# A change to a kernel

A Trainium2 kernel in Tile for eight cores. Each change is traced through the code before it is run; then its result is given, and at the end why.

## The inputs

From the reference program:

~~~python
D_MODEL = 2048
BATCH = 1
SEQ = 256
DEPTH = 1
N_META = 16
CHUNK = 64
MIX_WIDTH = D_MODEL
GLA_WIDTH = MIX_WIDTH // 2
POOL_WIDTH = MIX_WIDTH - GLA_WIDTH
GLA_HEADS = 4
GLA_DV = GLA_WIDTH // GLA_HEADS
GLA_DK = GLA_DV // 2
GLA_KW = GLA_HEADS * GLA_DK
GATE_RANK = 16
GATE_TAU = 16.0
POOL_WINDOWS = (2, 4, 8, 16)
POOL_GROUPS = len(POOL_WINDOWS)
POOL_GC = POOL_WIDTH // POOL_GROUPS
D_FF = 4 * D_MODEL
EPS = 1e-6
SPLIT_POINTS = (
    GLA_KW,
    2 * GLA_KW,
    2 * GLA_KW + GLA_WIDTH,
    2 * GLA_KW + 2 * GLA_WIDTH,
    2 * GLA_KW + 2 * GLA_WIDTH + GATE_RANK,
)
D_IN = 2 * GLA_KW + 2 * GLA_WIDTH + GATE_RANK + POOL_WIDTH
kernel_name = "hybrid_gla_multiscale_pool_meta"
_drawn_inputs = setup_float32
def setup_float32(seed: int = 0) -> dict:
    key = jax.random.key(0)
    ks = jax.random.split(key, 16)
    f32 = jnp.float32
    nrm = lambda k, shape, s: jax.random.normal(k, shape, f32) * s
    return {
        "x": nrm(ks[0], (BATCH, SEQ, D_MODEL), 1.0),
        "meta_tokens": nrm(ks[1], (N_META, D_MODEL), 1.0),
        "norm1_w": 1.0 + nrm(ks[2], (DEPTH, D_MODEL), 0.02),
        "w_in": nrm(ks[3], (DEPTH, D_MODEL, D_IN), D_MODEL ** -0.5),
        "gate_w2": nrm(ks[4], (DEPTH, GATE_RANK, GLA_KW), GATE_RANK ** -0.5),
        "gate_b": nrm(ks[5], (DEPTH, GLA_KW), 0.1),
        "gla_norm_w": 1.0 + nrm(ks[6], (DEPTH, GLA_DV), 0.02),
        "pool_w": nrm(ks[7], (DEPTH, POOL_GROUPS, POOL_GC, POOL_GC), POOL_GC ** -0.5),
        "pool_scale": 1.0 + nrm(ks[8], (DEPTH, POOL_WIDTH), 0.1),
        "w_out": nrm(ks[9], (DEPTH, MIX_WIDTH, D_MODEL), MIX_WIDTH ** -0.5),
        "norm2_w": 1.0 + nrm(ks[10], (DEPTH, D_MODEL), 0.02),
        "mlp_w1": nrm(ks[11], (DEPTH, D_MODEL, D_FF), D_MODEL ** -0.5),
        "mlp_w2": nrm(ks[12], (DEPTH, D_FF, D_MODEL), D_FF ** -0.5),
        "final_norm_w": 1.0 + nrm(ks[13], (D_MODEL,), 0.02),
    }
def setup_float32(seed=0):
    import zlib
    import numpy as np
    out = dict(_drawn_inputs(seed))
    spreads = {}
    factors = {'norm1_w': 3.012,
     'gate_b': 3.486,
     'gla_norm_w': 20.308,
     'norm2_w': 10.806,
     'final_norm_w': 21.343,
     'pool_scale': 3.202}
    for name, (base, spread) in spreads.items():
        noise = np.random.default_rng([zlib.crc32(name.encode()), seed]).standard_normal(out[name].shape)
        drawn = base * np.exp(spread * noise) if base else spread * noise
        out[name] = __import__('jax').numpy.asarray(drawn.astype(out[name].dtype))
    for name, factor in factors.items():
        out[name] = (out[name] * factor).astype(out[name].dtype)
    return out
def setup_inputs():
    return {k: jnp.asarray(v).astype(jnp.bfloat16) for k, v in setup_float32(0).items()}
~~~

## The kernel

This version passes the check below.

~~~python
import math
import ml_dtypes
import numpy as np
from concourse import mybir, bass
F32 = mybir.dt.float32
BF = mybir.dt.bfloat16
I32 = mybir.dt.int32
ALU = mybir.AluOpType
ACTF = mybir.ActivationFunctionType
AX = mybir.AxisListType
GROUPS = [list(range(8))]
EPS = 1e-6
D = 2048
KT = 16
def input_shard_spec():
    ax = ("core_a", "core_b", "hbm")
    head = ("core_a", "core_b")
    return {
        "gate_w2": (None, None, head),
        "gate_b": (None, head),
        "gla_norm_w": (None, "hbm"),
        "pool_w": (None, head, "hbm", None),
        "pool_scale": (None, head),
        "w_out": (None, None, ax),
        "norm2_w": (None, ax),
        "mlp_w1": (None, None, ax),
        "mlp_w2": (None, ax, None),
        "final_norm_w": (ax,),
    }
def _tables():
    ident = np.eye(128, dtype=np.float32)
    causal = (np.arange(128)[:, None] <= np.arange(128)[None, :]).astype(np.float32)
    sel8 = np.zeros((128, 16), np.float32)
    for p in range(128):
        sel8[p, p // 8] = 1.0
    common = np.concatenate([ident, causal, sel8], axis=1)
    per = np.zeros((8, 128, 258), np.float32)
    per16 = np.zeros((8, 16, 128), np.float32)
    for pid in range(8):
        w = (2, 4, 8, 16)[pid // 2]
        cur = np.zeros((128, 128), np.float32)
        prev = np.zeros((128, 128), np.float32)
        for t in range(128):
            for u in range(t - w + 1, t + 1):
                if u >= 0:
                    cur[u, t] += 1.0 / w
                else:
                    prev[128 + u, t] += 1.0 / w
            cur[t, t] -= 1.0
        per[pid, :, 0:128] = cur
        per[pid, :, 128:256] = prev
        per[pid, :, 256 + pid // 4] = 1.0
        per16[pid] = prev[112:128]
    return common.astype(ml_dtypes.bfloat16), per.astype(ml_dtypes.bfloat16), per16.astype(ml_dtypes.bfloat16)
def kernel(tc, ins, outs):
    nc = tc.nc
    x, meta, w_in = ins["x"], ins["meta_tokens"], ins["w_in"]
    out = outs[0]
    common_np, per_np, per16_np = _tables()
    c_tab = nc.inline_tensor(common_np, name="common_table")
    p_tab = nc.inline_tensor(per_np, name="core_table")
    p16_tab = nc.inline_tensor(per16_np, name="meta_table")
    from contextlib import ExitStack
    with ExitStack() as es:
        W = es.enter_context(tc.sbuf_pool(name="w", bufs=1))
        psT = es.enter_context(tc.psum_pool(name="psT", bufs=4))
        psA = es.enter_context(tc.psum_pool(name="psA", bufs=4))
        def sb(shape, dt, name, tag=None):
            return W.tile(shape, dt, name=name, tag=tag or name)
        def ptf(shape, name):
            return psT.tile(shape, F32, name=name, tag="T")
        def pt(shape, dt, name):
            return psT.tile(shape, dt, name=name, tag="T")
        def pa(shape, name):
            return psA.tile(shape, F32, name=name, tag="A")
        PIECES = [[(0, 64), (64, 64), (128, 64), (192, 64)], [(0, 64), (64, 64), (128, 64), (192, 32), (224, 32)]]
        C0 = 192
        NR = [144, 128]
        COL = [0, 144]
        poolG = [sb([128, 8, 256], BF, f"poolG{b}") for b in range(2)]
        glaG = [sb([128, 8, 130], BF, f"glaG{b}") for b in range(2)]
        hG = [sb([128, 8, 258], BF, f"hG{b}") for b in range(2)]
        rG = [[sb([128, 8, n], BF, f"rG{b}_{j}") for j, (_, n) in enumerate(PIECES[b])] for b in range(2)]
        fG = [[sb([128, 8, C0], BF, f"fGa{b}"), sb([128, 8, 260 - C0], BF, f"fGb{b}")] for b in range(2)]
        pP = [sb([128, 16, NR[b]], BF, f"pP{b}") for b in range(2)]
        rA = [sb([128, 8, NR[b]], BF, f"rA{b}") for b in range(2)]
        rB = [sb([128, 8, NR[b]], BF, f"rB{b}") for b in range(2)]
        shared = [t[:] for t in rA + rB + poolG + glaG + hG + rG[0] + rG[1] + fG[0] + fG[1]]
        cc = es.enter_context(tc.collective(replica_groups=GROUPS, shared_outs=shared, sems=24))
        es.enter_context(tc.manual_schedule())
        sems = list(cc.sems)
        def gather(dst, src):
            s = sems.pop()
            inc = cc.remote_dma_broadcast_einops(dst[:].bitcast(I32), src[:].bitcast(I32), remote_sem=s, repeat="R p f -> S p R f")
            cc.wait_inc(s, inc, acquire=[dst[:]])
        def a2a(dst, src):
            s = sems.pop()
            inc = cc.remote_dma_broadcast_einops(dst[:], src, remote_sem=s, rearrange="R p S c -> S p R c")
            cc.wait_inc(s, inc, acquire=[dst[:]])
        AHEAD = 4
        stream = []
        hold = {}
        def paced(out_, in_):
            d = nc.sync.dma_start(out=out_, in_=in_)
            if len(stream) in hold:
                tc.add_manual_dep(d.ins, hold[len(stream)].ins.name,
                                  mybir.DependencyInfo(mybir.DependencyClass.Sync, mybir.DependencyReason.DATA), reason="exchange first")
            if len(stream) >= AHEAD:
                tc.add_manual_dep(d.ins, stream[-AHEAD].ins.name,
                                  mybir.DependencyInfo(mybir.DependencyClass.Sync, mybir.DependencyReason.DATA), reason="pace")
            stream.append(d)
        ctab = sb([128, 272], BF, "ctab")
        xb = [sb([128, D], BF, f"x{b}") for b in range(2)]
        xm = sb([16, D], BF, "xm")
        xm8 = sb([128, 256], BF, "xm8")
        n1r = sb([16, 128], BF, "n1r")
        wg = sb([128, KT, 16], BF, "wg")
        win = sb([128, KT, 512], BF, "win")
        gw2 = sb([16, 128], BF, "gw2")
        gbr = sb([1, 128], BF, "gbr")
        vecs = sb([5, 128], BF, "vecs")
        ptab = sb([128, 258], BF, "ptab")
        tprev16 = sb([16, 128], BF, "ptab16")
        pw = sb([128, 256], BF, "pw")
        wv = w_in[0].rearrange("(k p) c -> p k c", p=128)
        nc.scalar.dma_start(out=ctab[:], in_=c_tab[:, :])
        for hf in range(2):
            nc.sync.dma_start(out=xb[0][:, hf * 1024:hf * 1024 + 1024], in_=x[0, 0:128, hf * 1024:hf * 1024 + 1024])
        nc.scalar.dma_start(out=n1r[:], in_=ins["norm1_w"][0, :].rearrange("(k p) -> k p", p=128))
        nc.scalar.dma_start(out=xm[:], in_=meta[:, :])
        nc.scalar.preload_act_table_set("natural_log_exp_and_others")
        pid = nc.sync.partition_id()
        col = pid * 512 + (pid + 2) // 8 * 16
        def load_win(k0, k1):
            nc.sync.dma_start(out=win[:, k0:k1, :], in_=wv[:, k0:k1, bass.ds(col, 512)])
        load_win(0, 3)
        load_win(3, 6)
        nc.sync.dma_start(out=xm8[:], in_=meta[:, :].rearrange("r (c f) -> (r c) f", f=256))
        nc.sync.dma_start(out=wg[:], in_=wv[:, :, 3072:3088])
        load_win(6, 9)
        nc.sync.dma_start(out=gw2[:], in_=ins["gate_w2"][0, :, :])
        nc.sync.dma_start(out=gbr[:], in_=ins["gate_b"][:, :])
        load_win(9, 12)
        load_win(12, 14)
        load_win(14, 16)
        nc.sync.dma_start(out=ptab[:], in_=p_tab[bass.ds(pid, 1), :, :].rearrange("a p c -> p (a c)"))
        nc.sync.dma_start(out=tprev16[:], in_=p16_tab[bass.ds(pid, 1), :, :].rearrange("a p c -> p (a c)"))
        nc.sync.dma_start(out=vecs[0:1, :], in_=ins["gla_norm_w"][:, :])
        nc.sync.dma_start(out=vecs[1:3, :], in_=ins["pool_scale"][0, :].rearrange("(a p) -> a p", p=128))
        nc.sync.dma_start(out=vecs[3:5, :], in_=ins["norm2_w"][0, :].rearrange("(a p) -> a p", p=128))
        for hf in range(2):
            nc.sync.dma_start(out=xb[1][:, hf * 1024:hf * 1024 + 1024], in_=x[0, 128:256, hf * 1024:hf * 1024 + 1024])
        nc.sync.dma_start(out=pw[:], in_=ins["pool_w"][0, 0, :, :])
        wo = sb([128, 16, 256], BF, "wo")
        wov = ins["w_out"][0].rearrange("(k p) c -> p k c", p=128)
        xr = sb([128, 2, 256], BF, "xr")
        fnw = sb([128, 256], BF, "fnw")
        fnws = sb([128, 256], F32, "fnws")
        w1 = [sb([128, KT, 256], BF, f"w1_{i}") for i in range(4)]
        w1v = ins["mlp_w1"][0].rearrange("(k p) c -> p k c", p=128)
        w2 = [sb([128, 2, D], BF, f"w2_{i}") for i in range(2)]
        w2v = ins["mlp_w2"][0].rearrange("(m p) c -> p m c", p=128)
        def load_w2(i, dst):
            for m in range(2):
                for c in range(0, D, 1024):
                    paced(dst[:, m, c:c + 1024], w2v[:, 2 * i + m, c:c + 1024])
        def load_w1(i):
            for k in range(0, KT, 4):
                paced(w1[i][:, k:k + 4], w1v[:, k:k + 4, i * 256:(i + 1) * 256])
        def load_weights(part):
            if part == 0:
                paced(xr[:], x[0].rearrange("(b p) c -> p b c", p=128)[:, :, bass.ds(pid * 256, 256)])
                for k in (0, 4, 8, 12):
                    paced(wo[:, k:k + 4], wov[:, k:k + 4])
                load_w1(0)
                load_w1(1)
            elif part == 1:
                load_w1(2)
                load_w1(3)
            elif part == 2:
                load_w2(0, w2[0])
            else:
                for i in range(1, 4):
                    load_w2(i, w2[i])
                paced(fnw[:], ins["final_norm_w"][:].partition_broadcast(128))
        zero = sb([128, 256], BF, "zero")
        nc.vector.memset(zero[:], 0.0)
        def warm(n, into=None):
            ps = pt([128, 256], F32, "warm")[:] if into is None else into
            for _ in range(n):
                nc.tensor.matmul(ps, zero[:, 0:128], zero[:, 0:ps.shape[1]], start=True, stop=True)
        onesf = sb([128, 128], F32, "onesf")
        nc.gpsimd.memset(onesf[:], 1.0)
        onesb = sb([128, 272], BF, "onesb")
        nc.gpsimd.memset(onesb[:], 1.0)
        epsb = {}
        for n_ in (256, D):
            epsb[n_] = sb([128, 1], F32, f"eps{n_}")
            nc.gpsimd.memset(epsb[n_][:], n_ * EPS)
        sT = [sb([128, 128], BF, f"sT{b}") for b in range(2)]
        for b in range(2):
            nc.gpsimd.memset(sT[b][:], 0.0)
        ident = ctab[:, 0:128]
        identf = sb([128, 128], F32, "identf")
        causal = sb([128, 128], I32, "causal")
        sel8 = sb([128, 16], F32, "sel8")
        nc.gpsimd.tensor_copy(sel8[:], ctab[:, 256:272])
        nc.gpsimd.tensor_copy(identf[:], ident)
        nc.gpsimd.tensor_copy(causal[:], ctab[:, 128:256])
        b80 = sb([128, 1], F32, "b80")
        nc.gpsimd.memset(b80[:], 80.0)
        tcur, tprev = ptab[:, 0:128], ptab[:, 128:256]
        flags = sb([128, 2], F32, "flags")
        mIb = [sb([128, 128], BF, f"mI{i}") for i in range(2)]
        mI = [t[:] for t in mIb]
        def half_selectors():
            nc.gpsimd.tensor_copy(flags[:], ptab[:, 256:258])
            for i in range(2):
                nc.gpsimd.tensor_scalar(out=mI[i], in0=ident, scalar1=flags[:, i:i + 1], scalar2=None, op0=ALU.mult)
        def vec_cols(src, n, name, scale=1.0):
            ps = pt([128, 16], BF, "psvec")
            nc.tensor.transpose(ps[:, 0:n], src[0:n, :], ident[0:n, 0:n])
            t = sb([128, n], F32, name)
            nc.vector.tensor_scalar(out=t[:], in0=ps[:, 0:n], scalar1=scale, scalar2=None, op0=ALU.mult)
            return t
        xT = sb([128, KT, 272], BF, "xT")
        junk = sb([128, D], BF, "junk")
        R = sb([128, 272], F32, "R")
        rm = sb([16, 1], F32, "rm")
        def rsq(dst, src, n):
            nc.scalar.activation(dst, src, ACTF.Ln, bias=epsb[n][0:dst.shape[0], :])
            nc.scalar.activation(dst, dst, ACTF.Exp, scale=-0.5)
        def trans_q(b, k0):
            ps = pt([128, 4, 128], BF, "psx")
            for k in range(4):
                nc.tensor.transpose(ps[:, k, :], xb[b][:, (k0 + k) * 128:(k0 + k + 1) * 128], ident)
            return ps
        def trans_x(b, half):
            ps = pt([128, 8, 128], BF, "psx")
            for k8 in range(8):
                k = half * 8 + k8
                nc.tensor.transpose(ps[:, k8, :], xb[b][:, k * 128:(k + 1) * 128], ident)
            return ps
        def evac_x(b, half, ps, act=False, q=None):
            c0 = 16 + 128 * b
            if q is not None:
                k0 = 8 * half + 4 * q
                nc.vector.tensor_tensor(out=xT[:, k0:k0 + 4, c0:c0 + 128], in0=ps[:, 4 * q:4 * q + 4],
                                        in1=n1[:, k0:k0 + 4].unsqueeze(2).to_broadcast([128, 4, 128]), op=ALU.mult)
            elif act:
                for k8 in range(8):
                    nc.scalar.activation(xT[:, 8 * half + k8, c0:c0 + 128], ps[:, k8, :], ACTF.Copy, scale=n1[:, 8 * half + k8:8 * half + k8 + 1])
            else:
                nc.vector.tensor_tensor(out=xT[:, 8 * half:8 * half + 8, c0:c0 + 128], in0=ps[:],
                                        in1=n1[:, 8 * half:8 * half + 8].unsqueeze(2).to_broadcast([128, 8, 128]), op=ALU.mult)
        ss = sb([128, 2], F32, "ss")
        rs = sb([128, 2], F32, "rs")
        ssm = sb([128, 1], F32, "ssm")
        rstd = [rs[:, b:b + 1] for b in range(2)]
        ssh = sb([128, 2], F32, "ssh")
        def stats(b):
            if b == 0:
                nc.scalar.activation(junk[:], xb[b][:], ACTF.Square, accum_out=ss[:, b:b + 1])
            else:
                for hf in range(2):
                    nc.scalar.activation(junk[:, hf * 1024:hf * 1024 + 1024], xb[b][:, hf * 1024:hf * 1024 + 1024], ACTF.Square, accum_out=ssh[:, hf:hf + 1])
        def stats_meta():
            nc.scalar.activation(junk[:, 0:256], xm8[:], ACTF.Square, accum_out=ssm[:])
            psz = pt([16, 1], F32, "psz")
            nc.tensor.matmul(psz[:], sel8[:], ssm[:], start=True, stop=True)
            return psz
        def make_R(b):
            c0, n = ((0, 16), (16, 128), (144, 128))[b]
            ps = (ptf if b < 2 else pa)([128, 128], "psR")
            r = rm[:] if b == 0 else rstd[b - 1]
            nc.tensor.matmul(ps[:, 0:n], r.to_broadcast([n, 128]), identf[0:n, 0:n], start=True, stop=True)
            nc.vector.tensor_copy(R[:, c0:c0 + n], ps[:, 0:n])
        COL = [0, 144]
        def proj_mm(ps, b, blk, k0, k1):
            n, c0 = NR[b], COL[b]
            for k in range(k0, k1):
                nc.tensor.matmul(ps, win[:, k, blk * 128:blk * 128 + 128], xT[:, k, c0:c0 + n], start=(k == 0), stop=(k == KT - 1))
        def send_proj(b, pss):
            n = NR[b]
            pay = pP[b]
            dst = pay[:, 0:8, :].rearrange("p (i d) c -> p i d c", d=2)
            nb = 4 // len(pss)
            for t, ps in enumerate(pss):
                src = ps.unsqueeze(2).to_broadcast([128, nb, 2, n])
                if t % 2 == 0:
                    nc.scalar.copy(dst[:, t * nb:(t + 1) * nb], src)
                else:
                    nc.vector.tensor_copy(dst[:, t * nb:(t + 1) * nb], src)
            a2a(rA[b], pay[:, 0:8, :])
            two = pay[:].rearrange("p (h s two) c -> p h s two c", h=2, two=2)
            last = nc.vector.tensor_copy(two[:, 1, :, 0, :], two[:, 0, :, 0, :])
            a2a(rB[b], pay[:].rearrange("p (s two) c -> p s two c", two=2)[:, :, 0, :])
            return last
        nat_m = sb([16, 256], BF, "nat_m")
        nat = [sb([128, 256], BF, f"nat{b}") for b in range(2)]
        def natural_mm(b, meta_rows=False, pool=None):
            o = 0 if meta_rows else NR[b] - 128
            n = 16 if meta_rows else 128
            ps = (pool or pa)([n, 2, 128], "psn")
            for vi in range(2):
                for i in range(2):
                    nc.tensor.matmul(ps[:, vi, :], rB[b][:, 2 + 4 * vi + i, o:o + n], mI[i], start=(i == 0), stop=(i == 1))
            return ps[:].rearrange("p a c -> p (a c)")
        LNQS = -0.5 * math.log(128.0)
        EQ2 = sb([128, 256], F32, "EQ")
        EK2 = sb([128, 256], F32, "EK")
        EQ = [EQ2[:, 128 * b:128 * b + 128] for b in range(2)]
        EK = [EK2[:, 128 * b:128 * b + 128] for b in range(2)]
        sc = sb([128, 4], F32, "sc")
        bias = sb([128, 4], F32, "bias")
        Em = sb([128, 16], F32, "Em")
        gT = sb([16, 272], BF, "gT")
        glr_m = sb([16, 16], BF, "glr_m")
        glr = sb([128, 2, 16], BF, "glr")
        psgl = {}
        def gate_proj(g):
            n, c0 = (16, 0) if g == 0 else (128, 128 * g - 112)
            psgl[g] = pt([128, 16], F32, "psgl")
            for k in range(KT):
                nc.tensor.matmul(psgl[g][0:n, :], xT[:, k, c0:c0 + n], wg[:, k, :], start=(k == 0), stop=(k == KT - 1))
        def gate_low(b):
            nc.vector.tensor_scalar(out=glr[:, b, :], in0=psgl[1 + b][:], scalar1=rstd[b], scalar2=None, op0=ALU.mult)
            if b == 0:
                nc.vector.tensor_scalar(out=glr_m[:], in0=psgl[0][0:16, :], scalar1=rm[:], scalar2=None, op0=ALU.mult)
        def gate_in(b):
            ps = (psT if b == 0 else psA).tile([16, 144], BF, name="psgT", tag="T" if b == 0 else "A")
            nc.tensor.transpose(ps[:, 16:144], glr[:, b, :], ident)
            if b == 0:
                nc.tensor.transpose(ps[:, 0:16], glr_m[:], ident[0:16, 0:16])
            lo = 16 * b
            nc.vector.tensor_copy(gT[:, COL[b]:COL[b] + NR[b]], ps[:, lo:144])
        ab = sb([128, 272], F32, "ab")
        mn = sb([128, 272], F32, "mn")
        G = sb([128, 272], F32, "G")
        E = sb([128, 2, 256], F32, "E")
        def gates(b):
            cs = slice(COL[b], COL[b] + NR[b])
            pg = (ptf if b == 0 else pa)([128, 144], "pg")[:, 0:NR[b]]
            nc.tensor.matmul(pg, gw2[:], gT[:, cs], start=True, stop=False)
            nc.tensor.matmul(pg, gbr[:], onesb[0:1, 0:NR[b]], start=False, stop=True)
            nc.scalar.activation(ab[:, cs], pg, ACTF.Abs)
            nc.vector.tensor_scalar(out=mn[:, cs], in0=pg, scalar1=0.0, scalar2=None, op0=ALU.min)
            nc.scalar.activation(ab[:, cs], ab[:, cs], ACTF.Exp, scale=-1.0)
            nc.scalar.activation(ab[:, cs], ab[:, cs], ACTF.Ln, bias=1.0)
        def cumulate(b):
            cs = slice(COL[b], COL[b] + NR[b])
            nc.vector.tensor_tensor_scan(out=G[:, cs], data0=mn[:, cs], data1=ab[:, cs],
                                         initial=0.0 if b == 0 else G[:, 143:144], op0=ALU.add, op1=ALU.subtract)
        def decays(b):
            r0, r1, g0 = G[:, 79:80], G[:, 207:208], G[:, 15:16]
            r = (r0, r1)[b]
            nc.gpsimd.tensor_scalar(out=bias[:, 2 * b:2 * b + 1], in0=r, scalar1=1.0 / 16, scalar2=None, op0=ALU.mult)
            nc.gpsimd.tensor_scalar(out=bias[:, 2 * b + 1:2 * b + 2], in0=r, scalar1=-1.0 / 16, scalar2=LNQS, op0=ALU.mult, op1=ALU.add)
            if b == 0:
                nc.gpsimd.tensor_tensor(out=sc[:, 0:1], in0=r0, in1=g0, op=ALU.subtract)
                nc.gpsimd.tensor_scalar(out=Em[:], in0=G[:, 0:16], scalar1=g0, scalar2=None, op0=ALU.subtract)
            else:
                nc.gpsimd.tensor_tensor(out=sc[:, 1:2], in0=r1, in1=r0, op=ALU.subtract)
                nc.gpsimd.tensor_tensor(out=sc[:, 2:3], in0=r1, in1=g0, op=ALU.subtract)
        def expo(b):
            rows = slice(16 + 128 * b, 144 + 128 * b)
            es = slice(128 * b, 128 * b + 128)
            nc.scalar.activation(E[:, 1, es], G[:, rows], ACTF.Exp, scale=-1.0 / 16, bias=bias[:, 2 * b:2 * b + 1])
            nc.scalar.activation(E[:, 0, es], G[:, rows], ACTF.Exp, scale=1.0 / 16, bias=bias[:, 2 * b + 1:2 * b + 2])
            if b == 0:
                nc.scalar.activation(Em[:], Em[:], ACTF.Exp, scale=-1.0 / 16)
                nc.scalar.activation(sc[:, 0:1], sc[:, 0:1], ACTF.Exp, scale=1.0 / 16)
            else:
                nc.scalar.activation(sc[:, 1:3], sc[:, 1:3], ACTF.Exp, scale=1.0 / 16)
        def expo_rows(b):
            rows = slice(16 + 128 * b, 144 + 128 * b)
            es = slice(128 * b, 128 * b + 128)
            nc.vector.tensor_tensor(out=EK[b], in0=E[:, 1, es], in1=R[:, rows], op=ALU.mult)
            nc.vector.tensor_tensor(out=EQ[b], in0=E[:, 0, es], in1=R[:, rows], op=ALU.mult)
            if b == 0:
                nc.gpsimd.tensor_tensor(out=Em[:], in0=Em[:], in1=R[:, 0:16], op=ALU.mult)
        ppay = [sb([128, 256], BF, f"ppay{b}") for b in range(2)]
        cv = [sb([128, 128], BF, f"cv{b}") for b in range(2)]
        def pool_conv(b):
            ps = pt([128, 128], F32, "psc")
            if b == 0:
                nc.tensor.matmul(ps[:], nat_m[:, 128:256], tprev16, start=True, stop=False)
            else:
                nc.tensor.matmul(ps[:], nat[0][:, 128:256], tprev, start=True, stop=False)
            nc.tensor.matmul(ps[:], nat[b][:, 128:256], tcur, start=False, stop=True)
            nc.vector.tensor_copy(cv[b][:], ps[:])
        def pool_mm(b):
            ps2 = [(pa if b == 0 else ptf)([128, 128], "psp") for _ in range(2)]
            for dh in range(2):
                nc.tensor.matmul(ps2[dh][:], pw[:, dh * 128:(dh + 1) * 128], cv[b][:], start=True, stop=True)
            return ps2
        gpay = [sb([128, 130], BF, f"gpay{b}") for b in range(2)]
        S0 = sb([128, 128], F32, "S0")
        ki = [sb([128, 128], BF, f"ki{b}") for b in range(2)]
        qd = [sb([128, 128], BF, f"qd{b}") for b in range(2)]
        Sb = [sb([128, 128], BF, f"Sb{b}") for b in range(2)]
        ke = sb([128, 16], BF, "ke")
        keT = sb([16, 128], BF, "keT")
        kn = sb([128, 128], BF, "kn")
        rr = [sb([128, 128], F32, f"rr{b}") for b in range(2)]
        er = [sb([128, 128], F32, f"er{b}") for b in range(2)]
        o2 = [sb([128, 128], BF, f"o2{b}") for b in range(2)]
        def keys(b):
            o = NR[b] - 128
            nc.vector.tensor_tensor(out=ki[b][:], in0=rA[b][:, 1, o:o + 128], in1=EK[b], op=ALU.mult)
            nc.vector.tensor_tensor(out=qd[b][:], in0=rA[b][:, 0, o:o + 128], in1=EQ[b], op=ALU.mult)
            if b == 0:
                nc.vector.tensor_tensor(out=ke[:], in0=rA[0][:, 1, 0:16], in1=Em[:], op=ALU.mult)
        def scores(b):
            pss = pt([128, 128], F32, "pss")
            nc.tensor.matmul(pss[:], ki[b][:], qd[b][:], start=True, stop=True)
            return pss
        def mask(b, pss):
            nc.vector.copy_predicated(sT[b][:], causal[:], pss[:])
        def meta_keys():
            ps = pt([16, 128], BF, "pske")
            nc.tensor.transpose(ps[:], ke[:], ident)
            return ps
        def meta_state():
            ps0 = pa([128, 128], "ps0")
            nc.tensor.matmul(ps0[:], keT[:], nat_m[:, 0:128], start=True, stop=True)
            nc.vector.tensor_scalar(out=Sb[0][:], in0=ps0[:], scalar1=sc[:, 0:1], scalar2=None, op0=ALU.mult)
            return ps0
        def gla_o(b):
            pso = pa([128, 128], "pso")
            nc.tensor.matmul(pso[:], nat[b][:, 0:128], sT[b][:], start=True, stop=False)
            nc.tensor.matmul(pso[:], Sb[b][:], qd[b][:], start=False, stop=True)
            return pso
        Sd = sb([128, 128], F32, "Sd")
        def block_state():
            pskn = pt([128, 128], BF, "pskn")
            nc.tensor.transpose(pskn[:], ki[0][:], ident)
            nc.vector.tensor_copy(kn[:], pskn[:])
            psd = pt([128, 128], F32, "psd")
            nc.tensor.matmul(psd[:], kn[:], nat[0][:, 0:128], start=True, stop=True)
            nc.scalar.copy(Sd[:], psd[:])
        def next_state():
            nc.scalar.activation(S0[:], S0[:], ACTF.Copy, scale=sc[:, 2:3])
            nc.vector.scalar_tensor_tensor(out=Sb[1][:], in0=Sd[:], scalar=sc[:, 1:2], in1=S0[:], op0=ALU.mult, op1=ALU.add)
        def r_mm(b, pool=None):
            o = NR[b] - 128
            psr = (pool or pa)([128, 128], "psr")
            for i in range(2):
                nc.tensor.matmul(psr[:], mI[i], rB[b][:, 4 + i, o:o + 128], start=(i == 0), stop=(i == 1))
            return psr
        def mix(b, fill, mid=lambda: None, early=lambda: None):
            psr = r_mm(b, None if b == 0 else ptf)
            psn = natural_mm(b, pool=None if b == 0 else ptf)
            psm_ = natural_mm(0, True) if b == 0 else None
            nc.vector.tensor_tensor(out=rr[b][:], in0=psr[:], in1=R[:, 16 + 128 * b:144 + 128 * b], op=ALU.mult)
            nc.scalar.activation(nat[b][:], psn, ACTF.Copy, scale=rstd[b])
            early()
            nc.scalar.activation(er[b][:], rr[b][:], ACTF.Relu, bias=b80[:])
            nc.scalar.activation(er[b][:], er[b][:], ACTF.Exp, scale=-1.0, bias=b80[:])
            nc.scalar.activation(er[b][:], er[b][:], ACTF.Ln, bias=1.0)
            nc.scalar.activation(er[b][:], er[b][:], ACTF.Exp, scale=-1.0)
            if b == 0:
                nc.vector.tensor_scalar(out=nat_m[:], in0=psm_, scalar1=rm[:], scalar2=None, op0=ALU.mult)
            fill(0)
            ps0 = meta_state() if b == 0 else None
            pool_conv(b)
            pso = gla_o(b)
            fill(1)
            mid()
            ps2 = pool_mm(b)
            nc.scalar.activation(o2[b][:], pso[:], ACTF.Square)
            nc.vector.scalar_tensor_tensor(out=rr[b][:], in0=rr[b][:], scalar=glaw[:], in1=er[b][:], op0=ALU.mult, op1=ALU.mult)
            nc.vector.tensor_tensor(out=gpay[b][:, 0:128], in0=pso[:], in1=rr[b][:], op=ALU.mult)
            fill(3)
            pq = pt([128, 1], F32, "pq")
            nc.tensor.matmul(pq[:], o2[b][:], onesb[:, 0:1], start=True, stop=True)
            nc.vector.tensor_copy(gpay[b][:, 128:130].bitcast(F32), pq[:])
            gather(glaG[b], gpay[b])
            fill(2)
            nc.scalar.activation(ppay[b][:, 128:256], ps2[1][:], ACTF.Copy, scale=vc[:, 2:3])
            last = nc.vector.tensor_scalar(out=ppay[b][:, 0:128], in0=ps2[0][:], scalar1=vc[:, 1:2], scalar2=None, op0=ALU.mult)
            gather(poolG[b], ppay[b])
            if b == 0:
                nc.scalar.copy(S0[:], ps0[:])
            return last
        hres = [sb([128, 256], F32, f"hres{b}") for b in range(2)]
        hpay = [sb([128, 258], BF, f"hpay{b}") for b in range(2)]
        ysb = sb([128, 4, 256], BF, "ysum")
        hb = [sb([128, 256], BF, f"hb{b}") for b in range(2)]
        jk = [sb([128, 256], BF, f"jk{b}") for b in range(2)]
        ha = [sb([128, 256], F32, f"ha{b}") for b in range(2)]
        rh = [sb([128, 4], F32, f"rh{b}") for b in range(2)]
        def pool_sum(b):
            pv = poolG[b][:].rearrange("p (g j) c -> p g j c", j=2)
            for g2 in range(2):
                gs = slice(2 * g2, 2 * g2 + 2)
                nc.vector.tensor_tensor(out=ysb[:, gs], in0=pv[:, gs, 0, :], in1=pv[:, gs, 1, :], op=ALU.add)
        def wout_pool(b, then=lambda: None):
            h = hres[b]
            psp = pt([128, 256], F32, "psp2")
            for i in range(8):
                g, dh = i // 2, i % 2
                nc.tensor.matmul(psp[:], ysb[:, g, dh * 128:(dh + 1) * 128], wo[:, 8 + i, :], start=(i == 0), stop=(i == 7))
            nc.vector.tensor_tensor(out=hb[b][:], in0=psp[:], in1=h[:], op=ALU.add)
            then()
            last = send_h(b)
            nc.vector.tensor_tensor(out=h[:], in0=psp[:], in1=h[:], op=ALU.add)
            return last
        def head_rstd(b):
            ssg = glaG[b][:, :, 128:130].bitcast(F32).rearrange("p (h j) c -> p h (j c)", j=2)
            nc.vector.tensor_tensor(out=rh[b][:], in0=ssg[:, :, 0], in1=ssg[:, :, 1], op=ALU.add)
            rsq(rh[b][:], rh[b][:], 256)
        def wout_gla(b):
            h = hres[b]
            ph = []
            for hd in range(4):
                ph.append((pa if hd < 2 or b == 0 else ptf)([128, 256], "ph"))
                for j in range(2):
                    r = hd * 2 + j
                    nc.tensor.matmul(ph[hd][:], glaG[b][:, r, 0:128], wo[:, r, :], start=(j == 0), stop=(j == 1))
            nc.scalar.activation(ha[b][:], ph[1][:], ACTF.Copy, scale=rh[b][:, 1:2])
            nc.vector.scalar_tensor_tensor(out=h[:], in0=ph[0][:], scalar=rh[b][:, 0:1], in1=xr[:, b, :], op0=ALU.mult, op1=ALU.add)
            pool_sum(b)
            nc.vector.scalar_tensor_tensor(out=ha[b][:], in0=ph[2][:], scalar=rh[b][:, 2:3], in1=ha[b][:], op0=ALU.mult, op1=ALU.add)
            nc.vector.scalar_tensor_tensor(out=h[:], in0=ph[3][:], scalar=rh[b][:, 3:4], in1=h[:], op0=ALU.mult, op1=ALU.add)
            nc.vector.tensor_tensor(out=h[:], in0=h[:], in1=ha[b][:], op=ALU.add)
        def send_h(b):
            ps = pt([128, 2, 128], BF, "pth")
            for ct in range(2):
                nc.tensor.transpose(ps[:, ct, :], hb[b][:, ct * 128:(ct + 1) * 128], ident)
            nc.scalar.activation(jk[b][:], hb[b][:], ACTF.Square, accum_out=hpay[b][:, 256:258].bitcast(F32))
            last = nc.vector.tensor_tensor(out=hpay[b][:, 0:256].rearrange("p (t c) -> p t c", t=2), in0=ps[:],
                                           in1=vc[:, 3:5].unsqueeze(2).to_broadcast([128, 2, 128]), op=ALU.mult)
            gather(hG[b], hpay[b])
            return last
        aTb = sb([128, 2, 8, 128], BF, "aT")
        aT = [aTb[:, b] for b in range(2)]
        r2 = [sb([128, 1], F32, f"r2_{b}") for b in range(2)]
        def mlp_scale(b):
            if True:
                nc.vector.tensor_reduce(out=r2[b][:], in_=hG[b][:, :, 256:258].bitcast(F32).rearrange("p r c -> p (r c)"), axis=AX.X, op=ALU.add)
                nc.vector.tensor_scalar(out=r2[b][:], in0=r2[b][:], scalar1=1.0 / D, scalar2=EPS, op0=ALU.mult, op1=ALU.add)
                nc.vector.reciprocal(r2[b][:], r2[b][:])
        psu = {}
        def mlp1(b, mps, pool=None, part=None):
            for mp in mps:
                if part in (None, 0):
                    psu[0] = (pool or pa)([128, 2, 128], "psu")
                ps = psu[0]
                for m2 in range(2):
                    if part is not None and part // 2 != m2:
                        continue
                    for k in range(KT) if part is None else range(part % 2 * 8, part % 2 * 8 + 8):
                        r, ct = k // 2, k % 2
                        nc.tensor.matmul(ps[:, m2, :], w1[mp][:, k, m2 * 128:(m2 + 1) * 128],
                                         hG[b][:, r, ct * 128:(ct + 1) * 128], start=(k == 0), stop=(k == KT - 1))
                if part not in (None, 3):
                    continue
                up = sb([128, 2, 128], BF, f"up{b}_{mp}", tag=f"up{mp % 2}")
                nc.scalar.activation(up[:], ps[:], ACTF.Relu)
                nc.vector.tensor_tensor(out=aT[b][:, 2 * mp:2 * mp + 2, :], in0=up[:], in1=ps[:], op=ALU.mult)
        def w2r(m, piece):
            c0, n = piece
            return w2[m // 2][:, m % 2, :].rearrange("p (s c) -> p s c", s=8)[:, :, c0:c0 + n]
        def send_y(b, j, ps, act):
            pay = sb([128, 8, PIECES[b][j][1]], BF, f"mp{b}_{j}")
            if act:
                nc.scalar.activation(pay[:], ps[:], ACTF.Copy, scale=r2[b][:])
            else:
                nc.vector.tensor_scalar(out=pay[:], in0=ps[:], scalar1=r2[b][:], scalar2=None, op0=ALU.mult)
            a2a(rG[b][j], pay[:])
        pm = []
        def mlp2_stream(b, m0, m1):
            if m0 == 0:
                pm.extend(pa([128, 8, 64], "psm2") for _ in range(4))
            for m in range(m0, m1):
                for j in range(4):
                    nc.tensor.matmul(pm[j][:], aT[b][:, m, :], w2r(m, PIECES[b][j]), start=(m == 0), stop=(m == 7))
        def mlp2_piece(b, j, act):
            ps = pt([128, 8, PIECES[b][j][1]], F32, "psm3")
            for m in range(8):
                nc.tensor.matmul(ps[:], aT[b][:, m, :], w2r(m, PIECES[b][j]), start=(m == 0), stop=(m == 7))
            send_y(b, j, ps, act)
        y = [sb([128, 256], F32, f"y{b}") for b in range(2)]
        fpay = [[sb([128, C0], BF, f"fpa{b}"), sb([128, 260 - C0], BF, f"fpb{b}")] for b in range(2)]
        psy = {}
        ysum = [sb([128, 256], F32, f"ys{b}") for b in range(2)]
        def sum_piece(b, j, pe=False):
            c0, n = PIECES[b][j]
            if not pe:
                nc.vector.tensor_reduce(out=ysum[b][:, c0:c0 + n], in_=rG[b][j][:].rearrange("p r c -> p c r"), axis=AX.X, op=ALU.add)
                src = ysum[b][:, c0:c0 + n]
            else:
                ps = pa([128, n], "psy")
                for r in range(8):
                    nc.tensor.matmul(ps[:], ident, rG[b][j][:, r, :], start=(r == 0), stop=(r == 7))
                src = ps[:]
            nc.vector.tensor_tensor(out=y[b][:, c0:c0 + n], in0=src, in1=hres[b][:, c0:c0 + n], op=ALU.add)
        def send_f(b, part):
            c0, c1 = (0, C0) if part == 0 else (C0, 256)
            n = c1 - c0
            jk = sb([128, n], BF, f"jf{b}_{part}")
            nc.scalar.activation(jk[:], y[b][:, c0:c1], ACTF.Square,
                                 accum_out=fpay[b][1][:, 256 - C0 + 2 * part:256 - C0 + 2 * part + 2].bitcast(F32))
            last = nc.vector.tensor_tensor(out=fpay[b][part][:, 0:n], in0=y[b][:, c0:c1], in1=fnws[:, c0:c1], op=ALU.mult)
            gather(fG[b][part], fpay[b][part])
            return last
        r3 = [sb([128, 1], F32, f"r3_{b}") for b in range(2)]
        ot = {}
        def final_rstd(b):
            nc.vector.tensor_reduce(out=r3[b][:], in_=fG[b][1][:, :, 256 - C0:260 - C0].bitcast(F32), axis=AX.XY, op=ALU.add)
            rsq(r3[b][:], r3[b][:], D)
            ot[b] = sb([128, 8, 256], BF, f"ot{b}", tag=f"x{b}")
        def final_scale(b, r0, r1, act):
            nc.vector.tensor_scalar(out=ot[b][:, r0:r1, 0:C0], in0=fG[b][0][:, r0:r1, :], scalar1=r3[b][:], scalar2=None, op0=ALU.mult)
            if act:
                nc.scalar.activation(ot[b][:, r0:r1, C0:256], fG[b][1][:, r0:r1, 0:256 - C0], ACTF.Copy, scale=r3[b][:])
            else:
                nc.vector.tensor_scalar(out=ot[b][:, r0:r1, C0:256], in0=fG[b][1][:, r0:r1, 0:256 - C0], scalar1=r3[b][:], scalar2=None, op0=ALU.mult)
        def final_store(b, r0, r1):
            return nc.sync.dma_start(out=out[0, b * 128:(b + 1) * 128, r0 * 256:r1 * 256].rearrange("p (r c) -> p r c", c=256), in_=ot[b][:, r0:r1, :])
        warm(11)
        t0 = trans_x(0, 0)
        n1 = vec_cols(n1r, 16, "n1", D ** 0.5)
        t1 = [trans_q(0, 8), trans_q(0, 12)]
        psm = pt([128, KT, 16], BF, "psm")
        for k in range(KT):
            nc.tensor.transpose(psm[:, k, :], xm[:, k * 128:(k + 1) * 128], ident[0:16, 0:16])
        evac_x(0, 0, t0)
        nc.vector.tensor_tensor(out=xT[:, :, 0:16], in0=psm[:], in1=n1[:].unsqueeze(2).to_broadcast([128, KT, 16]), op=ALU.mult)
        nc.vector.tensor_tensor(out=xT[:, 8:12, 16:144], in0=t1[0][:], in1=n1[:, 8:12].unsqueeze(2).to_broadcast([128, 4, 128]), op=ALU.mult)
        stats(0)
        for k in range(4):
            nc.scalar.activation(xT[:, 12 + k, 16:144], t1[1][:, k, :], ACTF.Copy, scale=n1[:, 12 + k:13 + k])
        rsq(rs[:, 0:1], ss[:, 0:1], D)
        pp0 = [pa([128, 1, 144], "pst")[:] for _ in range(4)]
        def proj0(k0, k1):
            for k in range(k0, k1):
                for blk in range(4):
                    proj_mm(pp0[blk][:, 0], 0, blk, k, k + 1)
        def proj1(blk, k0=0, k1=KT):
            proj_mm(pp1[blk // 2][:, blk % 2], 1, blk, k0, k1)
        warm(6, pp0[0][:, 0])
        proj0(0, 6)
        gate_proj(1)
        gate_proj(0)
        psz = stats_meta()
        rsq(rm[:], psz[:], D)
        gate_low(0)
        make_R(1)
        proj0(6, 9)
        gate_in(0)
        proj0(9, 11)
        gates(0)
        proj0(11, 12)
        make_R(0)
        cumulate(0)
        decays(0)
        proj0(12, 16)
        expo(0)
        half_selectors()
        hold[3] = send_proj(0, pp0)
        expo_rows(0)
        t2 = trans_x(1, 0)
        t3 = trans_x(1, 1)
        vc = vec_cols(vecs, 5, "vc")
        glaw = sb([128, 1], F32, "glaw")
        nc.vector.tensor_scalar(out=glaw[:], in0=vc[:, 0:1], scalar1=16.0, scalar2=None, op0=ALU.mult)
        stats(1)
        nc.gpsimd.tensor_tensor(out=ss[:, 1:2], in0=ssh[:, 0:1], in1=ssh[:, 1:2], op=ALU.add)
        evac_x(1, 0, t2)
        pp1 = [pt([128, 2, 128], F32, "pst")[:] for _ in range(2)]
        warm(16)
        keys(0)
        for k in range(4):
            nc.scalar.activation(xT[:, 8 + k, 144:272], t3[:, k, :], ACTF.Copy, scale=n1[:, 8 + k:9 + k])
        proj1(0, 0, 8)
        pss0 = scores(0)
        pske = meta_keys()
        def fill0(i):
            if i == 0:
                proj1(2, 0, 4)
                warm(2)
            elif i == 1:
                warm(1)
            elif i == 2:
                proj1(2, 4, 12)
                proj1(0, 8, 12)
            else:
                warm(2)
        def early0():
            mask(0, pss0)
            nc.vector.tensor_copy(keT[:], pske[:])
        last = mix(0, fill0, early=early0)
        hold[9] = last
        load_weights(0)
        rsq(rs[:, 1:2], ss[:, 1:2], D)
        evac_x(1, 1, t3, q=1)
        block_state()
        warm(2)
        head_rstd(0)
        wout_gla(0)
        proj1(0, 12, 16)
        proj1(2, 12, 16)
        gate_proj(2)
        gate_low(1)
        hold[13] = wout_pool(0, lambda: proj1(1, 0, 8))
        gate_in(1)
        proj1(1, 8, 16)
        gates(1)
        proj1(3)
        make_R(2)
        hold[14] = send_proj(1, pp1)
        load_weights(1)
        cumulate(1)
        decays(1)
        warm(3)
        expo(1)
        expo_rows(1)
        w2b = sb([128, 4, D], BF, "w2b", tag="win")
        for i in range(2):
            w2.append(w2b[:, 2 * i:2 * i + 2])
        def mlp1p(mp, *parts):
            for p in parts:
                mlp1(0, [mp], None, p)
        mlp1p(0, 0, 1, 2)
        keys(1)
        next_state()
        mlp1p(0, 3)
        mlp1p(1, 0, 1)
        pss1 = scores(1)
        def fill1(i):
            if i == 0:
                mlp1p(1, 2)
            elif i == 1:
                mlp1p(1, 3)
        hold[21] = mix(1, fill1, early=lambda: mask(1, pss1))
        load_weights(2)
        mlp1p(2, 0, 1, 2, 3)
        mlp1p(3, 0)
        head_rstd(1)
        wout_gla(1)
        mlp1p(3, 1)
        hold[25] = wout_pool(1, lambda: mlp1p(3, 2))
        load_weights(3)
        mlp1p(3, 3)
        mlp_scale(0)
        mlp2_stream(0, 0, 2)
        mlp_scale(1)
        mlp1(1, [0, 1, 2, 3], ptf)
        nc.vector.tensor_scalar(out=fnws[:], in0=fnw[:], scalar1=D ** 0.5, scalar2=None, op0=ALU.mult)
        mlp2_stream(0, 2, 8)
        for j in range(4):
            send_y(0, j, pm[j], j % 2 == 0)
        mlp2_piece(1, 0, True)
        for j in range(4):
            sum_piece(0, j)
        send_f(0, 0)
        send_f(0, 1)
        mlp2_piece(1, 1, False)
        sum_piece(1, 0)
        mlp2_piece(1, 2, True)
        final_rstd(0)
        sum_piece(1, 1)
        for h in range(2):
            final_scale(0, 4 * h, 4 * h + 4, False)
        mlp2_piece(1, 3, True)
        mlp2_piece(1, 4, False)
        sum_piece(1, 2, True)
        send_f(1, 0)
        sum_piece(1, 3, True)
        sum_piece(1, 4, True)
        last = send_f(1, 1)
        for h in range(2):
            d = final_store(0, 4 * h, 4 * h + 4)
            tc.add_manual_dep(d.ins, last.ins.name,
                              mybir.DependencyInfo(mybir.DependencyClass.Sync, mybir.DependencyReason.DATA), reason="exchange first")
        final_rstd(1)
        for h in range(4):
            final_scale(1, 2 * h, 2 * h + 2, True)
            final_store(1, 2 * h, 2 * h + 2)
~~~

## The check

Each version is built for the chip and then run in the instruction-level simulator with its race detector on. The run must end, and the outputs must be finite and agree with the reference within bounds. A version can fail by a data race, a semaphore race, a deadlock, NaN or inf, wrong values, a read of memory that it has not written, or a refusal by the build. The simulator fills memory that was never written with NaN and refuses most reads of bytes that still belong to an earlier tile. Tile gives a tile its slot at its first write; tiles of one tag take their slots in the order in which the code first writes them, while other ready work may be reordered; a deadlock over slots is found when the kernel is built.

## Change 1, to the kernel above

~~~diff
--- before.py
+++ after.py
@@ -453,14 +453,18 @@
             psn = natural_mm(b, pool=None if b == 0 else ptf)
             psm_ = natural_mm(0, True) if b == 0 else None
             nc.vector.tensor_tensor(out=rr[b][:], in0=psr[:], in1=R[:, 16 + 128 * b:144 + 128 * b], op=ALU.mult)
-            nc.scalar.activation(nat[b][:], psn, ACTF.Copy, scale=rstd[b])
-            early()
+            if b == 0:
+                nc.vector.tensor_scalar(out=nat[b][:], in0=psn, scalar1=rstd[b], scalar2=None, op0=ALU.mult)
+            else:
+                nc.scalar.activation(nat[b][:], psn, ACTF.Copy, scale=rstd[b])
+                early()
             nc.scalar.activation(er[b][:], rr[b][:], ACTF.Relu, bias=b80[:])
             nc.scalar.activation(er[b][:], er[b][:], ACTF.Exp, scale=-1.0, bias=b80[:])
             nc.scalar.activation(er[b][:], er[b][:], ACTF.Ln, bias=1.0)
             nc.scalar.activation(er[b][:], er[b][:], ACTF.Exp, scale=-1.0)
             if b == 0:
                 nc.vector.tensor_scalar(out=nat_m[:], in0=psm_, scalar1=rm[:], scalar2=None, op0=ALU.mult)
+                early()
             fill(0)
             ps0 = meta_state() if b == 0 else None
             pool_conv(b)
@@ -489,6 +493,7 @@
         hb = [sb([128, 256], BF, f"hb{b}") for b in range(2)]
         jk = [sb([128, 256], BF, f"jk{b}") for b in range(2)]
         ha = [sb([128, 256], F32, f"ha{b}") for b in range(2)]
+        hc = sb([128, 256], F32, "hc", tag="ab")
         rh = [sb([128, 4], F32, f"rh{b}") for b in range(2)]
         def pool_sum(b):
             pv = poolG[b][:].rearrange("p (g j) c -> p g j c", j=2)
@@ -520,8 +525,9 @@
                     nc.tensor.matmul(ph[hd][:], glaG[b][:, r, 0:128], wo[:, r, :], start=(j == 0), stop=(j == 1))
             nc.scalar.activation(ha[b][:], ph[1][:], ACTF.Copy, scale=rh[b][:, 1:2])
             nc.vector.scalar_tensor_tensor(out=h[:], in0=ph[0][:], scalar=rh[b][:, 0:1], in1=xr[:, b, :], op0=ALU.mult, op1=ALU.add)
+            nc.scalar.activation(hc[:], ph[2][:], ACTF.Copy, scale=rh[b][:, 2:3])
+            nc.gpsimd.tensor_tensor(out=ha[b][:], in0=hc[:], in1=ha[b][:], op=ALU.add)
             pool_sum(b)
-            nc.vector.scalar_tensor_tensor(out=ha[b][:], in0=ph[2][:], scalar=rh[b][:, 2:3], in1=ha[b][:], op0=ALU.mult, op1=ALU.add)
             nc.vector.scalar_tensor_tensor(out=h[:], in0=ph[3][:], scalar=rh[b][:, 3:4], in1=h[:], op0=ALU.mult, op1=ALU.add)
             nc.vector.tensor_tensor(out=h[:], in0=h[:], in1=ha[b][:], op=ALU.add)
         def send_h(b):
@@ -656,24 +662,28 @@
         make_R(0)
         cumulate(0)
         decays(0)
-        proj0(12, 16)
+        proj0(12, 14)
+        for blk in range(4):
+            proj_mm(pp0[blk][:, 0], 0, blk, 14, 16)
+        hold[3] = send_proj(0, pp0)
         expo(0)
         half_selectors()
-        hold[3] = send_proj(0, pp0)
         expo_rows(0)
         t2 = trans_x(1, 0)
         t3 = trans_x(1, 1)
-        vc = vec_cols(vecs, 5, "vc")
+        vc_ps = pt([128, 16], BF, "psvec")
+        nc.tensor.transpose(vc_ps[:, 0:5], vecs[0:5, :], ident[0:5, 0:5])
+        vc = sb([128, 5], F32, "vc")
         glaw = sb([128, 1], F32, "glaw")
-        nc.vector.tensor_scalar(out=glaw[:], in0=vc[:, 0:1], scalar1=16.0, scalar2=None, op0=ALU.mult)
         stats(1)
         nc.gpsimd.tensor_tensor(out=ss[:, 1:2], in0=ssh[:, 0:1], in1=ssh[:, 1:2], op=ALU.add)
-        evac_x(1, 0, t2)
-        pp1 = [pt([128, 2, 128], F32, "pst")[:] for _ in range(2)]
-        warm(16)
+        evac_x(1, 0, t2, q=0)
+        evac_x(1, 0, t2, q=1)
+        pp1 = [psA.tile([128, 2, 128], F32, name="pst", tag="A")[:], pt([128, 2, 128], F32, "pst")[:]]
+        warm(10)
         keys(0)
-        for k in range(4):
-            nc.scalar.activation(xT[:, 8 + k, 144:272], t3[:, k, :], ACTF.Copy, scale=n1[:, 8 + k:9 + k])
+        nc.vector.tensor_copy(vc[:], vc_ps[:, 0:5])
+        nc.vector.tensor_scalar(out=glaw[:], in0=vc[:, 0:1], scalar1=16.0, scalar2=None, op0=ALU.mult)
         proj1(0, 0, 8)
         pss0 = scores(0)
         pske = meta_keys()
@@ -682,12 +692,9 @@
                 proj1(2, 0, 4)
                 warm(2)
             elif i == 1:
+                proj1(2, 4, 8)
+            elif i == 3:
                 warm(1)
-            elif i == 2:
-                proj1(2, 4, 12)
-                proj1(0, 8, 12)
-            else:
-                warm(2)
         def early0():
             mask(0, pss0)
             nc.vector.tensor_copy(keT[:], pske[:])
@@ -695,16 +702,14 @@
         hold[9] = last
         load_weights(0)
         rsq(rs[:, 1:2], ss[:, 1:2], D)
-        evac_x(1, 1, t3, q=1)
+        evac_x(1, 1, t3)
         block_state()
         warm(2)
         head_rstd(0)
         wout_gla(0)
-        proj1(0, 12, 16)
-        proj1(2, 12, 16)
-        gate_proj(2)
-        gate_low(1)
-        hold[13] = wout_pool(0, lambda: proj1(1, 0, 8))
+        proj1(0, 8, 16)
+        hold[13] = wout_pool(0, lambda: (proj1(2, 8, 16), gate_proj(2), gate_low(1)))
+        proj1(1, 0, 8)
         gate_in(1)
         proj1(1, 8, 16)
         gates(1)
~~~

### Trace

1. The diff, hunk by hunk.
 - `mix`: for b=0 the `nat[0]` evacuation moves to Vector, and `early()` moves behind the `nat_m` write.
 - New SBUF tile `hc`, [128,256] F32, `tag="ab"`, in pool `W` (bufs=1).
 - `wout_gla`: ACT writes `hc` from `ph[2]`, GpSimd adds `hc` into `ha[b]`, and the Vector line that did this goes.
 - Main part: `send_proj(0)` comes ahead of `expo(0)`, and `half_selectors` follows it. `vec_cols` is unrolled with its copy later. `evac_x(1,0)` is done in two quarters. `pp1[0]` moves to psum tag "A". There is less `warm`, and the ACT evacuation of `t3` goes.
 - `fill0`: its pieces are redistributed.
 - After `mix(0)`: all of `t3` is evacuated by one Vector op, and proj1, gate_proj and gate_low are reordered around `wout_pool(0)`.

2. `nat[0]` on Vector: `in0=psn` is one PSUM tensor of 256 columns with scalar `rstd[0]`, written to bf16 SBUF, which is legal. Moving `early()` does not strand a reader. `keT` is read by `meta_state` and `sT[0]` by `gla_o`, both after `early()`. The tiles `pss0` and `pske` stay live in tag T beside `t3`, three of four slots, until `early()`. `pp1[1]` is first written in `fill(0)`, after that. Closed.

3. Legality of the new GpSimd add: `hc` and `ha[b]` are both SBUF F32 [128,256]. The PSUM operand `ph[2]` is read by ACT only. The Trainium skill, on its PSUM page, bars GpSimd from PSUM, and this add does not touch it. The sum for `ha` is ph1·rh1 + ph2·rh2, the same value as before.

4. Order of the projection groups in a shared bank. `pp1[0]` holds blk 0 and 1, and `pp1[1]` holds blk 2 and 3. The Trainium skill on PSUM says that a first matmul clears the bits of the whole bank in its quadrants. Would blk 1 start inside blk 0's group? The trips are blk 0 over k 0..7, blk 2 over 0..3, blk 2 over 4..7, blk 0 over 8..15, blk 2 over 8..15, then blk 1 over 0..7 and 8..15, then blk 3. Blk 0 ends at k=15 before blk 1's k=0, and blk 2 ends before blk 3 starts. No open sum is lost.

5. Data of `xT` for block 1: k 0..7 come from the quarters `q=0` (k0=0, slice ps[0:4]) and `q=1` (k0=4, slice ps[4:8]). The matmuls before `evac_x(1, 1, t3)` use only k below 8, and that call writes k 8..15 in full before `proj1(0, 8, 16)`. Every k has a writer.

6. `vc` and `glaw`: `vc_ps` is transposed early, copied to `vc` after `keys(0)`, and `glaw` follows. Their readers are in `mix(0)` and `send_h`, later. `gate_low(1)` comes before `gate_in(1)`, and its `rstd[1]` is made by `rsq(rs[:, 1:2]...)` before it. `half_selectors` still precedes the first use of `mI` in `mix(0)`. These hold.

7. Psum tag A now has `pp1[0]` live from `proj1(0, 0, 8)` to `send_proj(1, pp1)`, leaving three slots. In `mix(0)`, `psr`, `psn` and `psm_` fit. After their reads come `ps0`, `pso`, `psp` and `psp`, with `ps0` kept until `nc.scalar.copy(S0[:], ps0[:])`. Together with `pp1[0]` that is five tiles on four slots. Does the second `psp` wait on itself? It needs `pso` released, whose readers are the Square on ACT and the `gpay` multiply on Vector. Both are written after `pool_mm`, but neither needs `psp`, and no earlier instruction on their engines needs it. On the engines this is a PE stall. It is a cycle only if slots must be found in the written order.

8. The same holds in `wout_gla(0)`: four `ph` in tag A beside `pp1[0]`. `ph[3]` must wait for `ph[1]` (ACT) or `ph[0]` (Vector). Those reads depend on `rh`, `xr` and finished matmuls, so again this is a stall if ready work may pass.

9. SBUF tag "ab": `ab = sb([128, 272], F32, "ab")` takes tag "ab" by its name, and `hc` now takes the same tag. The pool has bufs=1, so one slot of 1088 bytes per partition serves both. Each is one tile() call made once.
 - First write of `ab`: `gates(0)`, columns 0..143, by `nc.scalar.activation(ab[:, cs], pg, ACTF.Abs)`. `ab` takes the slot.
 - First write of `hc`: `wout_gla(0)`, by `nc.scalar.activation(hc[:], ph[2][:], ACTF.Copy, ...)`.
 - Later accesses of `ab`: `gates(1)` writes columns 144..271 with three ACT instructions, and `cumulate(1)` reads them on Vector. Both are written after `wout_gla(0)` and `wout_pool(0)`.
 A tile is released only behind all its accessors, so the slot reaches `hc` only after `cumulate(1)`.

10. Can `cumulate(1)` run first? The kernel enters `tc.manual_schedule()`, so the engines follow the written sequence. On ACT, the `hc` copy stands ahead of the Abs, Exp and Ln of `gates(1)`. The chain is: the `hc` write waits for release of `ab`; the release waits for `cumulate(1)`; `cumulate(1)` waits for the ACT writes in `gates(1)`; those stand behind the `hc` write on ACT. The Trainium skill's PSUM page states that ScalarE's queue is strict FIFO, so nothing on the chip lets them pass.
 A second path closes it on Vector. `h = h + ha[0]` waits for the GpSimd add, which waits for `hc`, and it is written ahead of the scan in `cumulate(1)`. The cycle is closed twice.

11. Could the tile be treated as released early? Then the `ab` accesses in `gates(1)` would touch a surrendered slot. The stated release rule does not give that, since the `ab` object is plainly used again. Only free reordering of ACT and Vector work across `wout_gla(0)` would open the cycle. No data dependence of `gates(1)` on `hc` exists, so that remains the residual chance.

12. Weighing: operands, values, accumulation groups and first writers close. The tag A overcommitment in steps 7 and 8 is possible trouble of the same kind. The shared single slot of `ab` and `hc` is met on every run in the written order, and needs no timing coincidence. The expected outcome is that the build finds a slot deadlock at the first write of `hc`, or earlier at the second `psp` if slots are handed out strictly in written order.

Verdict before the run: it deadlocks (chance of passing: 7 in 100).

### Result

The version deadlocked.

~~~text
concourse.bass_interp.DeadlockException: Deadlock detected!
Tile hc_265 (needed by I-660, InstActivation from kernel.py::528) is waiting for a slot of tag 'ab' of pool 'w' (bufs=1); all of that tag's slots are held by ab_227.
If the tiles on a line above must be live at the same time, raise bufs= for their tag or give some of them another tag.
Core 0, ins I-661, InstTensorTensor from kernel.py::529 deadlocked waiting for instruction I-660, InstActivation from kernel.py::528 to complete in instruction I-661
Core 0, ins I-665, InstTensorTensor from kernel.py::532 deadlocked waiting for instruction I-661, InstTensorTensor from kernel.py::529 to complete in instruction I-665
Core 0, ins I-683, InstTensorTensor from kernel.py::509 deadlocked waiting for instruction I-665, InstTensorTensor from kernel.py::532 to complete in instruction I-683
Core 0, ins I-709, InstTensorScalarPtr from kernel.py::327 deadlocked waiting for instruction I-683, InstTensorTensor from kernel.py::509 to start in instruction I-709
Core 0, ins I-711, InstMatmult from kernel.py::536 deadlocked waiting for instruction I-683, InstTensorTensor from kernel.py::509 to complete in instruction I-711
Core 0, ins I-712, InstMatmult from kernel.py::536 deadlocked waiting for instruction I-683, InstTensorTensor from kernel.py::509 to complete in instruction I-712
Core 0, ins I-712, InstMatmult from kernel.py::536 deadlocked waiting for instruction I-711, InstMatmult from kernel.py::536 to start in instruction I-712
Core 0, ins I-713, InstActivation from kernel.py::537 deadlocked waiting for instruction I-683, InstTensorTensor from kernel.py::509 to complete in instruction I-713
Core 0, ins I-713, InstActivation from kernel.py::537 deadlocked waiting for instruction I-660, InstActivation from kernel.py::528 to start in instruction I-713
Core 0, ins I-714, InstTensorTensor from kernel.py::538 deadlocked waiti
~~~

## Trying a fix

Steps 9 and 10 found it: `hc_265` (I-660) waits for `ab_227` in the single slot of tag 'ab', and I-713, `gates(1)`, waits behind I-660 on ACT. `hc` needs a slot whose owner is finished; `junk` ends at `stats(1)` and is larger.

~~~diff
--- before.py
+++ after.py
@@ -494,5 +494,5 @@
         jk = [sb([128, 256], BF, f"jk{b}") for b in range(2)]
         ha = [sb([128, 256], F32, f"ha{b}") for b in range(2)]
-        hc = sb([128, 256], F32, "hc", tag="ab")
+        hc = sb([128, 256], F32, "hc", tag="junk")
         rh = [sb([128, 4], F32, f"rh{b}") for b in range(2)]
         def pool_sum(b):
~~~

The last access of `junk` is the ACT Square in `stats(1)`, written before `wout_gla(0)`, so its release needs nothing behind `hc`. Its slot holds 4096 bytes per partition against 1024 for `hc`, so SBUF does not grow. The remaining risk is tag A with `pp1[0]` live: `psp` and `ph[3]` wait for slots, but the readers of the holders do not depend on those tiles. A hidden race in the reordered sends is less likely. Chance of passing: 89 in 100.

The patched version passed the check.

The pass confirms that moving `hc` off tag 'ab' cures the fault, in the simulator and not on a chip. One reading is wrong: "I-713, `gates(1)`" is `kernel.py::537`, the `jk` Square in `send_h`; the printed lines show no wait of `gates(1)`, only that of I-709, `kernel.py::327`, which is `gate_low(1)` and feeds it. The patch gives up no part of the change. A tag of its own for `hc` would also part the lifetimes, for 1024 more bytes per partition, untried.

## Why change 1 failed

The deciding rule is the check's: a tile takes its slot at its first write, and in a bufs=1 pool a second tile of that tag waits until the first has had its last use. Before the change `ab` was alone on its tag, and the Vector line added `ph[2]` straight into `ha[b]`, so no other tile needed that slot.

On a chip. The build stops while the instructions are being ordered, so no program exists and nothing reaches a chip.

The trace in hindsight. The forecast was right. Step 9 decided it, by listing the accesses of `ab` on both sides of the first write of `hc`, and step 10 closed the cycle through ACT and Vector.

Recounted: `ab` is 272 × 4 = 1088 bytes per partition, and `gates(1)` covers columns 144 to 271. With `pp1[0]` counted, eight tiles of tag A pass through four slots in `mix(0)` and five in `wout_gla(0)`.

The result settles the doubt of step 11: no reordering opened the cycle. Step 11 leaves out TensorE, so reordering ACT and Vector work alone would not have been enough: the transpose of `gate_in(1)`, which feeds `gates(1)`, is written behind those of `send_h(0)` (I-711 and I-712), which wait for I-683 and so for `hc`. That is a third path beside the two of step 10. The patched version keeps the tag A pressure of steps 7 and 8 and passes, so "earlier at the second `psp`" in step 12 did not occur. Step 10 rested on an inference that `tc.manual_schedule()` keeps the written order; the waits to start in the message agree with it.

To carry over. When a new tile borrows the tag of an existing one in a bufs=1 pool, list every access of the old tile, including those in later calls for the next block. None of them may wait, through data or through the order on an engine, for the new tile's first write.
